# A change to a kernel

A Trainium2 kernel in raw Bass. Each change is traced through the code before it is run; then its result is given, and at the end why.

## The inputs

From the reference program:

~~~python
D_MODEL = 1024
BATCH = 1
SEQ = 2048
DEPTH = 1
DEC_BATCH = 8
DEC_SEQ = 4
PAST_LEN = 2048
PAGE_SIZE = 128
W_GROUP = D_MODEL // 4
D_MIX = 4 * W_GROUP
N_HEADS = 4
HEAD_DIM = W_GROUP // N_HEADS
N_IN_COLS = 9 * W_GROUP
CONV_A = 4
CONV_B = 3
RGLRU_C = 8.0
POOL_WINDOWS = (2, 4, 8, 16)
POOL_BUF = max(POOL_WINDOWS) - 1
POOL_GROUP = W_GROUP // len(POOL_WINDOWS)
D_FF = 4 * D_MODEL
Q_BLOCK = 128
SB_BIAS_INIT = -7.0
ALPHA = (2.0 * DEPTH) ** 0.25
BETA = (8.0 * DEPTH) ** -0.25
LN_EPS = 1e-5
kernel_name = "hybrid_parallel_heads_decode_step"
~~~

The reference program's inputs, by name, type and shape:

~~~text
x_prompt: float32 [1, 2048, 1024]
x_sample: float32 [8, 4, 1024]
cache_k: float32 [1, 160, 128, 4, 64]
cache_v: float32 [1, 160, 128, 4, 64]
state_rglru_h: float32 [1, 8, 256]
state_conv_a: float32 [1, 8, 3, 256]
state_conv_b: float32 [1, 8, 2, 256]
state_pool: float32 [1, 8, 15, 256]
page_table: int32 [8, 16]
ln_in_g: float32 [1024]
ln_in_b: float32 [1024]
w_in: float32 [1, 1024, 2304]
conv_a_w: float32 [1, 4, 256]
conv_a_b: float32 [1, 256]
lru_wa: float32 [1, 4, 64, 64]
lru_ba: float32 [1, 256]
lru_wx: float32 [1, 4, 64, 64]
lru_bx: float32 [1, 256]
lru_lambda: float32 [1, 256]
conv_b_w: float32 [1, 3, 256]
sb_bias: float32 [1, 4]
pool_w: float32 [1, 4, 64, 64]
pool_scale: float32 [1, 256]
w_out: float32 [1, 1024, 1024]
ln1_g: float32 [1, 1024]
ln1_b: float32 [1, 1024]
w_ff1: float32 [1, 1024, 4096]
w_ff2: float32 [1, 4096, 1024]
ln2_g: float32 [1, 1024]
ln2_b: float32 [1, 1024]
~~~

## The kernel

This version passes the check below. Parts that the changes do not touch are left out, as marked.

~~~python
from contextlib import ExitStack, contextmanager
import numpy as np
import concourse.bass as bass
from concourse import mybir
F32 = mybir.dt.float32
F32R = mybir.dt.float32r
I32 = mybir.dt.int32
ACT = mybir.ActivationFunctionType
ALU = mybir.AluOpType
P = 128
D = 1024
KT = D // P
SEQ = 2048
DECB, DECT = 8, 4
SMP = DECB * DECT
TOK = SEQ + SMP
BLK = 416
NB = TOK // BLK
ROW = 104
NR = BLK // ROW
NC_IN = 18
# ... lines 22 to 35 left out
HD = 64
NH = 4
PAGE = 128
NPG = 16
# ... lines 40 to 51 stand in the diff
K0 = AT[K, 0]
PCW, PCB, PBA, PBX, PLAM, PBW, PSC, PINV, NPV = 0, 4, 5, 6, 7, 8, 11, 12, 13
SO_H, SO_A, SO_B, SO_P = 0, 1 + DECB, 1 + DECB + BUFA * (1 + DECB), 1 + DECB + (BUFA + BUFB) * (1 + DECB)
SO_N = (1 + DECB) * (1 + BUFA + BUFB + BUFP)
NAT0 = NR
NATB = NAT0 + NR * NB
# ... lines 58 to 65 left out
def rev(ap):
    return ap[:, ::-1]
def groups_until(n):
    return sum(-(-(m % QT + 1) // 4) for m in range(n))
def build(nc, x_all, w_all, pvec, lnp, rows2, gates_a, gates_x, poolw, sbh, sbr, masks, ident_d, ck, cv, ptab,
          st_h, st_a, st_b, st_p, y_out, kv_out, so_out):
    ctx = ExitStack()
    with ctx:
        def sb(name, shape, dt=F32, stack=ctx):
            return stack.enter_context(nc.sbuf_tensor(name, shape, dt))
        def sem(name):
            return ctx.enter_context(nc.semaphore(name))
        proj_d = nc.dram_tensor("proj_scratch", (NC_IN, P, TOK), F32, kind="Internal").ap()
        x1_d = nc.dram_tensor("x1_scratch", (KT, P, TOK), F32, kind="Internal").ap()
        y_d = nc.dram_tensor("mixed_scratch", (KT, P, TOK), F32, kind="Internal").ap()
        vn_d = nc.dram_tensor("vnew_scratch", (SMP, 2 * P), F32, kind="Internal").ap()
        PS = ctx.enter_context(nc.psum_tensor("PS", [P, 8, 512], F32))
        ident = sb("ident", [P, P])
# ... lines 84 to 90 left out
        bias_h = sb("bias_h", [P, NH + 1])
        nbias_h = sb("nbias_h", [P, NH + 1])
# ... lines 93 to 101 left out
        with ExitStack() as e1:
            xh = sb("x_hi", [P, KT, TOK], F32R, e1)
            xl = sb("x_lo", [P, KT, TOK], F32R, e1)
            with ExitStack() as e:
                xin = sb("xin", [P, NR, D], F32, e)
                nat1 = sb("nat1", [P, NR, D], F32, e)
# ... lines 108 to 152 stand in the diff
        s_xin, s_t1st = sem("xin_in"), sem("x1_stored")
        s_ve, s_std, s_nmr = sem("var_made"), sem("std_made"), sem("nmr_made")
# ... lines 155 to 162 left out
        s_xc, s_gps, s_gev = sem("xc_made"), sem("gate_product_done"), sem("gate_evacuated")
        s_mxa, s_mxv = sem("mix_act_made"), sem("mix_dve_made")
        s_mst = [sem("ya_stored"), sem("yb_stored"), sem("yd_stored")]
# ... lines 166 to 169 left out
        s_pt = sem("page_table_in")
        s_kin = [sem(f"k_pages_in{n}") for n in range(RING)]
        s_ktr, s_kte, s_kmm = sem("k_transposed"), sem("kT_evacuated"), sem("k_product_done")
        s_zs, s_sns, s_zn = sem("z_sample_done"), sem("sn_sample_made"), sem("z_new_done")
        s_ws, s_wtr, s_wte = sem("w_sample_made"), sem("w_sample_transposed"), sem("wT_sample_made")
        s_vin = [sem(f"v_pages_in{n}") for n in range(RING)]
        s_vuse, s_vnuse = sem("v_pages_used"), sem("v_new_used")
        s_vnin = [sem("v_new_in0"), sem("v_new_in1")]
        s_vnt, s_vnat, s_vnst = sem("v_new_transposed"), sem("v_new_natural"), sem("v_new_stored")
        s_yse, s_yst = sem("yc_sample_made"), sem("yc_stored")
# ... lines 180 to 186 stand in the diff
        s_r, s_hh, s_hf, s_hl = sem("relu_made"), sem("h_hi_made"), sem("h_full_made"), sem("h_lo_made")
        s_fev = sem("mlp_evacuated")
        s_row, s_out, s_so = sem("row_scaled"), sem("y_stored"), sem("state_stored")
        s_rowfree = sem("nat3_free")
        def wait_apart(eng, sem, value):
            eng.wait_ge(sem, value)
            eng.nop(nofuse=True)
        class Tally:
            def __init__(self, eng, sem):
                self.eng, self.sem, self.base, self.n = eng, sem, 0, 0
            def up(self, ins):
                ins.then_inc(self.sem, 1)
# ... lines 199 to 212 left out
        def value_pages(eng, b, gs):
            for c in range(NPG // 4):
                ids = [eng.value_load(ptb[0:1, bass.ds(b * NPG + (c * 4 + g), 1)], min_val=0, max_val=cv.shape[0] - 1) for g in gs]
                eng.wait_ge(s_vuse, b * 4 + (c + 1))
                for g, page in zip(gs, ids):
                    eng.dma_start(vpg[:, c % RING, g, :], cv[bass.ds(page, 1)].rearrange("o p n -> p (o n)")).then_inc(
                        s_vin[c % RING], 16)
        block = ctx.enter_context(nc.Block())
        @block.sync
        def _(sp):
# ... lines 223 to 263 left out
            sp.dma_start(ptb[:, :], ptab).then_inc(s_pt, 16)
            for c in range(2):
                for n, (src, t) in enumerate(((proj_d, AT[Q, 0]), (kv_out, 0), (kv_out, 2))):
                    sp.dma_start(kqs[:, 2 * n + c, :], src[t + c, :, SEQ:TOK]).then_inc(s_kqs, 16)
            sp.wait_ge(s_pt, 16)
            with sp.Fori(0, NPG // 4) as c:
                for b in range(DECB):
                    ids = [sp.value_load(ptb[0:1, bass.ds(c * 4 + (b * NPG + g), 1)], min_val=0, max_val=ck.shape[0] - 1)
                           for g in range(4)]
                    sp.wait_ge(s_ktr, c * DECB + (b + 1))
                    for g in range(4):
                        sp.dma_start(kpg[:, b % RING, g, :], ck[bass.ds(ids[g], 1)].rearrange("o p n -> p (o n)")).then_inc(
                            s_kin[b % RING], 16)
# ... lines 277 to 301 stand in the diff
            def load_step(n, tile, u):
                sp.wait_ge(s_wl, n + (NC_IN - 1))
                load_raw(u, tile)
            W0 = NC_IN + PRO
            with sp.Fori(1, PRO // 2) as i:
                for u in range(2):
                    load_step(i * 2 + u, i * 2 + (NC_IN + u), u)
            with sp.Fori(0, NB - 1) as b:
                with sp.Fori(0, STEPS // 2) as i:
# ... lines 311 to 316 left out
            sp.wait_ge(s_out, 16 * NR * NB)
        @block.tensor
        def _(pe):
            def back(b, base, nat, ks=range(KT)):
                for k in ks:
                    if k >= 4:
                        pe.wait_ge(s_xf, b * KT + (base + k - 3))
                    for j in range(NR):
                        ins = pe.transpose(PS[:, 4 + k % 4, j * ROW:(j + 1) * ROW], nat[0:ROW, j, k * P:(k + 1) * P],
                                           ident[0:ROW, 0:ROW])
                    ins.then_inc(s_bt, 1)
            def step(slot, out, moving, first, last):
                for k in range(KT):
# ... lines 330 to 333 left out
                    ins = pe.matmul(out, w_l, mh, start=False, stop=(last and k == KT - 1))
# ... lines 335 to 351 left out
            mixed = 0
            def mixer_product(c, what):
                nonlocal mixed
                pe.wait_ge(s_xc, 2 * c + (1 if what < 2 else 2))
                src = mx[2] if what < 2 else mx[5]
                for a in range(0, TOK, CHW):
                    w = min(CHW, TOK - a)
                    if mixed >= 2:
                        pe.wait_ge(s_gev, mixed - 1)
                    pe.matmul(PS[:, 6 + mixed % 2, 0:w], gsel[:, c, what, :], src[:, a:a + w], start=True, stop=True).then_inc(s_gps, 1)
                    mixed += 1
            def qsel(b, h):
                return qbd[:, (2 * b + h) * P:(2 * b + h + 1) * P]
            def keys(c):
                for b in range(DECB + 1):
                    if b < DECB:
                        pe.wait_ge(s_kin[b % RING], c * (64 * DECB // RING) + 64 * (b // RING + 1))
                        pe.wait_ge(s_kte, c * DECB + (b + 1))
                        for h in range(2):
                            for g in range(4):
                                ins = pe.transpose(PS[:, 2 * (b % 2) + h, g * P:(g + 1) * P],
                                                   kpg[:, b % RING, g, h * P:(h + 1) * P], ident[:, :])
                        ins.then_inc(s_ktr, 1)
                    if b >= 1:
# ... lines 376 to 379 left out
                        for h in range(2):
                            ins = pe.matmul(PS[:, 4, :], qsel(d, h), kts[:, d % 2, h, :],
# ... lines 382 to 388 left out
            pe.sem_inc(s_vuse, RING)
            pe.sem_inc(s_kmm, 2)
            pe.sem_inc(s_sns, 1)
            for b in range(DECB):
                for h in range(2):
                    ins = pe.matmul(PS[:, 5, 0:DECT], qsel(b, h), kqs[:, 2 + h, b * DECT:(b + 1) * DECT],
                                    start=(b == 0 and h == 0), stop=(b == DECB - 1 and h == 1))
            ins.then_inc(s_zn, 1)
# ... lines 397 to 403 left out
            for what in (0, 1):
                mixer_product(1, what)
            keys(3)
            pe.wait_ge(s_ws, 1)
            for g in range(4):
                for j in range(4):
                    t = 4 * g + j
                    ins = pe.transpose(PS[:, g, j * P:(j + 1) * P], sS[:, t * P:(t + 1) * P], ident[:, :])
                ins.then_inc(s_wtr, 1)
# ... lines 413 to 436 stand in the diff
                    for j in range(4):
                        t = 4 * g + j
                        ins = pe.transpose(PS[:, 4 + g, j * P:(j + 1) * P], vT[:, t * P:(t + 1) * P], ident[:, :])
# ... lines 440 to 481 stand in the diff
            def weights(n):
                pe.wait_ge(s_wh, n + (NC_IN + 1))
                pe.wait_ge(s_wl, n + (NC_IN + 1))
            a_parts = lambda k: (ah[:, k, :], al[:, k, :])
            def out_proj(n, blk, before_first):
                pe.wait_ge(s_yh, blk * 2 + 2)
                pe.wait_ge(s_yl, blk * 2 + 2)
                for s in range(KT):
# ... lines 490 to 492 left out
                    else:
                        pe.wait_ge(s_oev, blk * KT + (s - 3))
                    step(s % 2, PS[:, s % 4, 0:BLK], a_parts, True, True).then_inc(s_step, 1)
            def ffn1(n, f, u):
                weights(n)
                pe.wait_ge(s_r, f + 1)
                step(u % 2, PS[:, u % 4, 0:BLK], a_parts, True, True).then_inc(s_step, 1)
# ... lines 500 to 510 left out
            def forward(src, lnb, j):
                pe.wait_ge(s_nat, lnb + (NATB + j - 1))
                for k in range(KT):
                    bank = 4 + 2 * (j % 2) + k // 4
                    ins = pe.transpose(PS[0:ROW, bank, (k % 4) * P:(k % 4 + 1) * P], src[:, k, j * ROW:(j + 1) * ROW], ident[:, :])
# ... lines 516 to 535 left out
            def iteration_tail(b, n):
# ... lines 537 to 559 left out
                for a in range(NN):
                    if a == 1:
                        pe.wait_ge(s_fev, b * (2 * KT) + (2 * KT + 4))
                    if 1 <= a <= NR:
                        forward(acc, ln2, a - 1)
# ... lines 565 to 570 stand in the diff
                forward(xr, 0, j)
            for q in range(4):
# ... lines 573 to 576 left out
            with pe.Fori(0, NB - 1) as b:
# ... lines 578 to 590 left out
        def _(act):
# ... lines 592 to 660 left out
            def new_scores():
                act.wait_ge(s_zn, 1)
                act.activation(sS[:, PAST:PAST + DECT], PS[:, 5, 0:DECT], ACT.Sigmoid, bias=bias_h[:, NH:NH + 1], scale=HD ** -0.5)
                act.activation(nS[:, PAST:PAST + DECT], PS[:, 5, 0:DECT], ACT.Sigmoid, bias=nbias_h[:, NH:NH + 1],
                               scale=-HD ** -0.5).then_inc(s_sns, 1)
            def keys(c):
                for b in range(DECB):
                    act.wait_ge(s_ktr, c * DECB + (b + RING + 1))
                    act.wait_ge(s_kmm, c * DECB + (b + 1))
                    act.activation(kts[:, b % 2, :, :], PS[:, 2 * (b % 2):2 * (b % 2) + 2, :], ACT.Copy).then_inc(s_kte, 1)
# ... lines 671 to 673 left out
                act.activation(nS[:, own_c], PS[:, 4, :], ACT.Sigmoid, bias=nbias_h[:, NH:NH + 1], scale=-HD ** -0.5).then_inc(s_sns, 1)
# ... lines 675 to 682 left out
            for g in range(4):
                act.wait_ge(s_wtr, g + 1)
# ... lines 685 to 730 stand in the diff
                act.wait_ge(s_step, n + 1)
                act.wait_ge(s_raw[u], n * 8 + (NC_IN + 4 - u) * 8)
                act.activation(wh[:, u, :], raw[:, u, :], ACT.Copy).then_inc(s_wh, 1)
            def cols(blk):
                return bass.ds(blk * BLK, BLK)
            def load_y(blk):
                act.dma_start(yin[:, :, :], y_d[:, :, cols(blk)].rearrange("k p t -> p k t")).then_inc(s_yin, 16)
            def load_x1(blk):
                act.dma_start(xr[:, :, :], x1_d[:, :, cols(blk)].rearrange("k p t -> p k t")).then_inc(s_x1in, 16)
            def split_y(blk):
                act.wait_ge(s_yin, blk * 16 + 16)
                for g in range(2):
                    act.activation(ah[:, 4 * g:4 * g + 4, :], yin[:, 4 * g:4 * g + 4, :], ACT.Copy).then_inc(s_yh, 1)
            def ln_std(lnb, j):
                act.wait_ge(s_ve, lnb + (NB + j + 1))
                act.activation(std[0:ROW, j:j + 1], var[0:ROW, j:j + 1], ACT.Sqrt).then_inc(s_std, 1)
            def ln_norm(lnb, j):
                act.wait_ge(s_nmr, lnb + (NB + j + 1))
                bank = 4 + 2 * (j % 2)
                norm(PS[0:ROW, bank:bank + 2, :].rearrange("p a b -> p (a b)"), nat3[0:ROW, j, :], j, j)
            def hidden_hi(f, at, u):
                act.wait_ge(s_hf, f + 1)
                act.activation(rbuf[:, u % 2, :], PS[:, u % 4, 0:BLK], ACT.Relu).then_inc(s_r, 1)
                wait_apart(act, s_r, f + 5)
                act.activation(tile_of(hh, at), rbuf[:, u % 2, :], ACT.Square).then_inc(s_hh, 1)
            def back_hi1(blk, q):
                back_hi(blk, NB * KT, xr, lambda k: ah[:, k, :], range(2 * q, 2 * q + 2))
            def norm1_task(blk, lnb, d):
                if 0 < d <= NR:
                    ln_norm(lnb, d - 1)
                if d < NR:
# ... lines 762 to 770 stand in the diff
                norm1_task(0, 0, d)
            for a in range(NN):
                hi_after(KT + a, a % 2)
                hidden_hi(a, a, a)
            def ffn_body(b, n):
                with act.Fori(0, (HF - NN) // 4) as i:
# ... lines 777 to 787 left out
            with act.Fori(0, NB - 1) as b:
                n = b * STEPS + PRO
                act.wait_ge(s_yl, b * 2 + 2)
                load_y(b + 1)
                part = ffn_body(b, n)
                next(part)
                act.wait_ge(s_fev, b * (2 * KT) + (KT + 4))
                load_x1(b + 1)
                next(part, None)
                split_y(b + 1)
                for s in range(SD_, SD2):
                    hi_after(n + s, s % 2)
                for d in range(SN_ - SD2):
                    hi_after(n + (SD2 + d), d % 2)
# ... lines 802 to 824 left out
        def _(dve):
# ... lines 826 to 829 left out
            def moments(srcs, width, seq):
                for j, src in enumerate(srcs):
                    for h in range(2):
                        ins = dve.bn_stats(bn[0:ROW, j, h, :], src[:, h * 512:(h + 1) * 512])
                own.up(ins)
                own.sync()
                for j in range(width):
                    ins = dve.bn_aggr(mv[0:ROW, j, :], bn[0:ROW, j, :, :])
# ... lines 838 to 923 left out
            for c in range(2):
# ... lines 925 to 988 left out
                for rows, t in ((low, lo_t), (high, hi_t)):
                    own.up(dve.scalar_tensor_tensor(out=mx[5][rows, 0:SEQ], in0=t[rows, BUFP:BUFP + SEQ], scalar=pv[rows, c, PINV:PINV + 1],
                                                    in1=mx[0][rows, BUFP:BUFP + SEQ], op0=ALU.mult, op1=ALU.subtract))
                    own.up(dve.scalar_tensor_tensor(out=s3(mx[5])[rows], in0=ext_of(t, BUFP)[rows][:, :, BUFP:], scalar=pv[rows, c, PINV:PINV + 1],
                                                    in1=ext[rows][:, :, BUFP:], op0=ALU.mult, op1=ALU.subtract))
                own.sync()
                cnt = lambda rows: mask[rows, DECT + 16 * c:DECT + 16 * c + 16]
                for rows, t in ((low, lo_t), (high, hi_t)):
                    own.up(dve.tensor_tensor(mx[5][rows, 0:16], t[rows, BUFP:BUFP + 16], cnt(rows), ALU.mult))
                own.sync()
# ... lines 999 to 1013 stand in the diff
                def result(n):
# ... lines 1015 to 1020 stand in the diff
                for n in range(2 * QT):
# ... lines 1022 to 1036 stand in the diff
            def lo_after(n, u):
                dve.wait_ge(s_step, n + 1)
                split_lo(u, n + (NC_IN + 3))
            def split_y(blk):
                dve.wait_ge(s_yin, blk * 16 + 16)
                for g in range(2):
                    dve.wait_ge(s_yh, blk * 2 + (g + 1))
                    dve.tensor_tensor(al[:, 4 * g:4 * g + 4, :], yin[:, 4 * g:4 * g + 4, :], ah[:, 4 * g:4 * g + 4, :].bitcast(F32),
                                      ALU.subtract).then_inc(s_yl, 1)
            def out_proj(n, blk):
                dve.wait_ge(s_x1in, blk * 16 + 16)
                for s in range(KT):
                    lo_after(n + s, s % 2)
                    dve.scalar_tensor_tensor(out=xr[:, s, :], in0=xr[:, s, :], scalar=ALPHA, in1=PS[:, s % 4, 0:BLK],
                                             op0=ALU.mult, op1=ALU.add).then_inc(s_oev, 1)
            def hidden_lo(f, at, u):
                dve.wait_ge(s_r, f + 5)
                dve.wait_ge(s_hl, f + 1)
                dve.tensor_tensor(hf[:, :], rbuf[:, u % 2, :], rbuf[:, u % 2, :], ALU.mult).then_inc(s_hf, 1)
                dve.wait_ge(s_hf, f + 3)
                dve.wait_ge(s_hh, f + 1)
                dve.tensor_tensor(tile_of(hl, at), hf[:, :], tile_of(hh, at).bitcast(F32), ALU.subtract).then_inc(s_hl, 1)
            def ln_var(lnb, j):
                dve.wait_ge(s_ft, lnb + (j + 1))
                bank = 4 + 2 * (j % 2)
                for h in range(2):
                    ins = dve.bn_stats(bn[0:ROW, j, h, :], PS[0:ROW, bank + h, :])
# ... lines 1064 to 1068 left out
            def ln_nmr(lnb, j):
# ... lines 1070 to 1072 left out
                dve.scalar_tensor_tensor(out=nmr[0:ROW, j:j + 1], in0=mv[0:ROW, j, 0:1], scalar=-1.0,
                                         in1=rstd[0:ROW, j:j + 1], op0=ALU.mult, op1=ALU.mult).then_inc(s_nmr, 1)
# ... lines 1075 to 1090 left out
            def ffn_body(b, n):
# ... lines 1092 to 1095 left out
                with dve.Fori(0, 2) as i:
# ... lines 1097 to 1100 left out
                with dve.Fori(0, HF // 4) as i:
                    for u in range(4):
                        lo_after(n + i * 4 + (SC_ + u), u % 2)
# ... lines 1104 to 1109 stand in the diff
                back_task(0, d)
            for a in range(NN):
                lo_after(KT + a, a % 2)
                hidden_lo(a, a, a)
            with own.loop(NB - 1, 24) as b:
                n = b * STEPS + PRO
                ffn_body(b, n)
                split_y(b + 1)
                for s in range(D1):
                    lo_after(n + (SD_ + s), s % 2)
                    if s % 2:
                        output(s // 2, s // 2, 1)
                out_proj(n + SE_, b + 1)
                for d in range(SN_ - SD2):
                    lo_after(n + (SD2 + d), d % 2)
                    if d % 2:
                        output((D1 + d) // 2, (D1 + d) // 2, 1)
# ... lines 1127 to 1144 left out
        def _(pool):
# ... lines 1146 to 1148 left out
            for c in range(2):
                if c:
                    pool.wait_ge(s_mfree, 3 * c)
                for dst, t in ((mx[0][:, BUFA:BUFA + SEQ], XA), (mx[1][:, 0:SEQ], GA)):
                    pool.dma_start(dst, proj_d[AT[t, c], :, 0:SEQ]).then_inc(s_mld[0], 16)
                pool.dma_start(ext_of(mx[0], BUFA)[:, :, BUFA:], new_of(proj_d[AT[XA, c]])).then_inc(s_mld[0], 16)
                pool.dma_start(ext_of(mx[0], BUFA)[:, :, 0:BUFA], st_a[c]).then_inc(s_mld[0], 16)
                pool.dma_start(mx[1][:, SEQ:TOK], proj_d[AT[GA, c], :, SEQ:TOK]).then_inc(s_mld[0], 16)
                pool.dma_start(hs[:, c, :], st_h[c]).then_inc(s_mld[0], 16)
                pool.wait_ge(s_mxv, 2 * c + 1)
                pool.dma_start(y_d[0 + c], mx[6][:, 0:TOK]).then_inc(s_mst[0], 16)
                pool.wait_ge(s_mfree, 3 * c + 1)
                pool.dma_start(mx[0][:, 0:TOK], proj_d[AT[XB, c]]).then_inc(s_mld[1], 16)
                pool.dma_start(mx[1][:, 0:TOK], proj_d[AT[GC, c]]).then_inc(s_mld[1], 16)
                pool.dma_start(mx[2][:, 0:TOK], proj_d[AT[GB, c]]).then_inc(s_mld[1], 16)
                pool.dma_start(ext_of(mx[3], BUFB)[:, :, 0:BUFB], st_b[c]).then_inc(s_mld[1], 16)
                pool.wait_ge(s_mxv, 2 * c + 2)
                pool.dma_start(y_d[2 + c], mx[4][:, 0:TOK]).then_inc(s_mst[1], 16)
                pool.wait_ge(s_mfree, 3 * c + 2)
                pool.dma_start(mx[0][:, BUFP:BUFP + SEQ], proj_d[AT[XP, c], :, 0:SEQ]).then_inc(s_mld[2], 16)
                pool.dma_start(ext_of(mx[0], BUFP)[:, :, BUFP:], new_of(proj_d[AT[XP, c]])).then_inc(s_mld[2], 16)
                pool.dma_start(ext_of(mx[0], BUFP)[:, :, 0:BUFP], st_p[c]).then_inc(s_mld[2], 16)
                pool.wait_ge(s_mxa, c + 1)
                pool.dma_start(y_d[6 + c], mx[6][:, 0:TOK]).then_inc(s_mst[2], 16)
            pool.wait_ge(s_mfree, 6)
            pool.dma_start(so_out, so[:, :, :]).then_inc(s_so, 16)
            with pool.Fori(0, 2) as hp:
                for n in range(2 * QT):
# ... lines 1177 to 1186 stand in the diff
                    pool.wait_ge(s_nat, lnb + (NATB + j + 1))
                    row = nat3[0:ROW, j, :]
                    own.op(pool.tensor_tensor(row, row, gb2[0:ROW, 0, :], ALU.mult))
                    pool.tensor_tensor(row, row, gb2[0:ROW, 1, :], ALU.add).then_inc(s_row, 1)
                    pool.wait_ge(s_row, b * NR + (j + 1))
                    pool.dma_start(y_out[bass.ds(b * BLK + j * ROW, ROW)], row).then_inc(s_out, 16)
                pool.wait_ge(s_out, b * (16 * NR) + 16 * NR)
                pool.sem_inc(s_rowfree, 1)
# ... lines 1195 to 1260 left out
~~~

## The check

Each version is built for the chip and then run in the instruction-level simulator with its race detector on. The run must end, and the outputs must be finite and agree with the reference within bounds. A version can fail by a data race, a semaphore race, a deadlock, NaN or inf, wrong values, a read of memory that it has not written, or a refusal by the build. The simulator fills memory that was never written with NaN and refuses most reads of bytes that still belong to an earlier tile. The race detector takes semaphore waits and drains, with what follows from them, as order. Queue order serves between TensorE's matmuls and transposes, except in the row-tile case below; on another engine it does not order a compute instruction's write after an earlier compute instruction's read, whatever the distance. It also counts as data races, when nothing orders them, two engines on one PSUM bank and 32-partition quadrant, reads included; two matmuls from different row tiles of one tiling mode into one bank and quadrant; and two Pool instructions in which different Q7 cores both read or both write the same 16 partitions, the cores being counted from each operand's start partition. A wait on an engine's compute instruction covers its earlier compute instructions. Most reads of SBUF or PSUM bytes last written under another tensor's name are refused, padding included.

## Change 1, to the kernel above

~~~diff
--- before.py
+++ after.py
@@ -40,12 +40,15 @@
 PAST = NPG * PAGE
 RING = 4
 QT = SEQ // P
+AHEAD = 2
+ZB = 3
 CHW = 512
 ALPHA = 2.0 ** 0.25
 EPS = 1e-5
 RC = 8.0
 BUFA, BUFB, BUFP = 3, 2, 15
 WINDOWS = (2, 4, 8, 16)
+BEHIND_PA = 6144
 XA, GA, XB, GB, GC, Q, K, V, XP = range(9)
 ORDER = [(g, c) for g in (XA, GA, XB, GC, GB, XP, K, V, Q) for c in (0, 1)]
 AT = {gc: n for n, gc in enumerate(ORDER)}
@@ -108,45 +111,47 @@
                 t1 = sb("t1", [P, KT, BLK], F32, e)
             with ExitStack() as e:
                 stage = sb("stage", [P, 2, TOK], F32, e)
-        with ExitStack() as e:
-            MW = SEQ + BUFP + DECB * (BUFP + DECT)
-            mx = [sb(f"mx{n}", [P, MW], F32, e) for n in range(8)]
-            qbd = sb("qbd", [P, 2368], F32, e)
-            kqs = sb("kqs", [P, 6, SMP], F32, e)
-            kpg = sb("kpg", [P, RING, 4, 2 * P], F32, e)
-            kts = sb("kts", [P, 2, 2, CHW], F32, e)
-            vpg = sb("vpg", [P, RING, 4, 2 * P], F32, e)
-            vnew = sb("vnew", [DECT, 2, 2 * P], F32, e)
-            vnat = sb("vnat", [SMP, 2 * P], F32, e)
-            sS = sb("sS", [P, PAST + DECT], F32, e)
-            nS = sb("nS", [P, PAST + DECT], F32, e)
-            pS = sb("pS", [P, PAST + DECT + 1], F32, e)
-            wtS = sb("wtS", [P, NPG, P], F32, e)
-            wtN = sb("wtN", [DECT, P], F32, e)
-            ycs = sb("ycs", [P, 2, SMP], F32, e)
-            ptb = sb("ptb", [1, DECB * NPG], I32, e)
-        with ExitStack() as e:
-            qT = sb("qT", [P, SEQ], F32, e)
-            kT = sb("kT", [P, SEQ], F32, e)
-            vT = sb("vT", [P, SEQ], F32, e)
-            vN = sb("vN", [P, QT, P], F32, e)
-            sP = sb("sP", [P, 2, SEQ], F32, e)
-            nP = sb("nP", [P, 2, SEQ], F32, e)
-            pP = sb("pP", [P, SEQ + 1], F32, e)
-            wtP = sb("wtP", [P, 2, CHW], F32, e)
-            ycT = sb("ycT", [P, SEQ], F32, e)
+        with ExitStack() as e2:
+            vpg = sb("vpg", [P, RING, 4, 2 * P], F32, e2)
+            vnew = sb("vnew", [DECT, 2, 2 * P], F32, e2)
+            wtS = sb("wtS", [P, NPG, P], F32, e2)
+            wtN = sb("wtN", [DECT, P], F32, e2)
+            ycs = sb("ycs", [P, 2, SMP], F32, e2)
+            ptb = sb("ptb", [1, DECB * NPG], I32, e2)
+            with ExitStack() as e:
+                MW = SEQ + BUFP + DECB * (BUFP + DECT)
+                mx = [sb(f"mx{n}", [P, MW], F32, e) for n in range(8)]
+                qbd = sb("qbd", [P, 2368], F32, e)
+                kqs = sb("kqs", [P, 6, SMP], F32, e)
+                kpg = sb("kpg", [P, RING, 4, 2 * P], F32, e)
+                kts = sb("kts", [P, 2, 2, CHW], F32, e)
+                vnat = sb("vnat", [SMP, 2 * P], F32, e)
+                sS = sb("sS", [P, PAST + DECT], F32, e)
+                nS = sb("nS", [P, PAST + DECT], F32, e)
+                pS = sb("pS", [P, PAST + DECT + 1], F32, e)
+            with ExitStack() as e:
+                qT = sb("qT", [P, SEQ], F32, e)
+                kT = sb("kT", [P, SEQ], F32, e)
+                vN = sb("vN", [P, QT, P], F32, e)
+                sP = sb("sP", [P, AHEAD + 1, SEQ], F32, e)
+                nP = sb("nP", [P, AHEAD + 1, SEQ], F32, e)
+                pP = sb("pP", [P, SEQ + 1], F32, e)
+                wtP = sb("wtP", [P, 2, CHW], F32, e)
+                ycT = sb("ycT", [P, SEQ], F32, e)
+                vT = sP[:, AHEAD, :]
         with ExitStack() as e:
             hh = sb("h_hi", [P, HF, BLK], F32R, e)
             hl = sb("h_lo", [P, HF, BLK], F32R, e)
+            acc = sb("mlp_sum", [P, KT, BLK], F32, e)
+            nat3 = sb("nat3", [P, NR, D], F32, e)
+            rbuf = sb("rbuf", [P, 2, BLK], F32, e)
+            hf = sb("hf", [P, BLK], F32, e)
+            gb2 = sb("gb2", [P, 2, D], F32, e)
+            sb("behind_pa", [P, BEHIND_PA], F32, e)
             ah = sb("a_hi", [P, KT, BLK], F32R, e)
             al = sb("a_lo", [P, KT, BLK], F32R, e)
             xr = sb("x_residual", [P, KT, BLK], F32, e)
-            acc = sb("mlp_sum", [P, KT, BLK], F32, e)
-            nat3 = sb("nat3", [P, NR, D], F32, e)
             yin = sb("y_block", [P, KT, BLK], F32, e)
-            rbuf = sb("rbuf", [P, 2, BLK], F32, e)
-            hf = sb("hf", [P, BLK], F32, e)
-            gb2 = sb("gb2", [P, 2, D], F32, e)
         s_const = sem("const_in")
         s_raw = [sem("raw_in0"), sem("raw_in1")]
         s_wh, s_wl = sem("w_hi_made"), sem("w_lo_made")
@@ -180,7 +185,7 @@
         s_qkv, s_pair, s_vtr, s_vnp = sem("qkv_in"), sem("pair_done"), sem("v_transposed"), sem("v_natural")
         s_z, s_sn, s_msk, s_w = sem("z_done"), sem("sn_made"), sem("diag_masked"), sem("w_made")
         s_tr, s_wt, s_av, s_yc = sem("w_transposed"), sem("wT_made"), sem("av_group_done"), sem("yc_made")
-        s_ycs = sem("yc_prompt_stored")
+        s_yc0, s_ycs = sem("yc_first_columns_stored"), sem("yc_prompt_stored")
         s_yin, s_x1in = sem("y_in"), sem("x1_in")
         s_yh, s_yl = sem("y_hi_made"), sem("y_lo_made")
         s_step, s_oev, s_ft = sem("step_done"), sem("outproj_evacuated"), sem("forward_transposed")
@@ -277,25 +282,29 @@
             sp.wait_ge(s_vnat, 2)
             sp.dma_start(vn_d, vnat[:, :]).then_inc(s_vnst, 16)
             sp.wait_ge(s_vnst, 16)
-            with sp.Fori(0, DECB // 2) as i:
-                for u in range(2):
-                    sp.wait_ge(s_vnuse, i * 2 + (u + 1))
-                    sp.dma_start(vnew[:, u, :], vn_d[bass.ds(i * (2 * DECT) + u * DECT, DECT)]).then_inc(s_vnin[u], 16)
-                    value_pages(sp, i * 2 + u, (0, 1))
+            for m in s_mst:
+                sp.wait_ge(m, 32)
+            sp.wait_ge(s_so, 16)
+            sp.wait_ge(s_wte, 5)
+            with sp.Fori(0, 2) as hp:
+                sp.wait_ge(s_pair, hp + 1)
+                sp.dma_start(vT, kv_out[bass.ds(hp + 2, 1), :, 0:SEQ].rearrange("o p t -> p (o t)")).then_inc(s_qkv, 16)
+                sp.dma_start(qT[:, :], proj_d[bass.ds(hp + AT[Q, 0], 1), :, 0:SEQ].rearrange("o p t -> p (o t)")).then_inc(s_qkv, 16)
+                sp.dma_start(kT[:, :], kv_out[bass.ds(hp, 1), :, 0:SEQ].rearrange("o p t -> p (o t)")).then_inc(s_qkv, 16)
+                with sp.Fori(0, DECB // 4) as i:
+                    for u in range(2):
+                        b = hp * (DECB // 2) + i * 2 + u
+                        sp.wait_ge(s_vnuse, b + 1)
+                        sp.dma_start(vnew[:, u, :], vn_d[bass.ds(b * DECT, DECT)]).then_inc(s_vnin[u], 16)
+                        value_pages(sp, b, range(4))
+                y_pair = y_d[bass.ds(hp + 4, 1)].rearrange("o p t -> p (o t)")
+                sp.wait_ge(s_yc, hp * 32 + (QT + 4))
+                sp.dma_start(y_pair[:, 0:CHW], ycT[:, 0:CHW]).then_inc(s_yc0, 16)
+                sp.wait_ge(s_yc, hp * 32 + 32)
+                sp.dma_start(y_pair[:, CHW:SEQ], ycT[:, CHW:SEQ]).then_inc(s_ycs, 16)
             sp.wait_ge(s_yse, 4)
             for c in range(2):
                 sp.dma_start(y_d[4 + c, :, SEQ:TOK], ycs[:, c, :]).then_inc(s_yst, 16)
-            sp.wait_ge(s_yst, 32)
-            for m in s_mst:
-                sp.wait_ge(m, 32)
-            sp.wait_ge(s_so, 16)
-            with sp.Fori(0, 2) as hp:
-                sp.wait_ge(s_pair, hp + 1)
-                sp.dma_start(qT[:, :], proj_d[bass.ds(hp + AT[Q, 0], 1), :, 0:SEQ].rearrange("o p t -> p (o t)")).then_inc(s_qkv, 16)
-                sp.dma_start(kT[:, :], kv_out[bass.ds(hp, 1), :, 0:SEQ].rearrange("o p t -> p (o t)")).then_inc(s_qkv, 16)
-                sp.dma_start(vT[:, :], kv_out[bass.ds(hp + 2, 1), :, 0:SEQ].rearrange("o p t -> p (o t)")).then_inc(s_qkv, 16)
-                sp.wait_ge(s_yc, hp * 32 + 32)
-                sp.dma_start(y_d[bass.ds(hp + 4, 1), :, 0:SEQ].rearrange("o p t -> p (o t)"), ycT[:, :]).then_inc(s_ycs, 16)
             sp.wait_ge(s_pair, 3)
             sp.wait_ge(s_ycs, 48)
             const(gb2[:, :, :], rows2)
@@ -413,24 +422,23 @@
             pe.wait_ge(s_sns, 6)
             pe.transpose(PS[0:DECT, 5, 0:P], sS[:, PAST:PAST + DECT], ident[:, :]).then_inc(s_wtr, 1)
             pe.wait_ge(s_wte, 5)
-            with pe.Fori(0, DECB // 2) as i:
-                for u in range(2):
-                    for c in range(4):
-                        pe.wait_ge(s_vin[c % RING], i * 128 + 64 * (u + 1))
-                        for g in range(4):
-                            for h in range(2):
-                                ins = pe.matmul(PS[:, h, bass.ds(i * 16 + u * 8, 8)], vpg[:, c % RING, g, h * P:(h + 1) * P],
-                                                wtS[:, 4 * c + g, bass.ds(i * 32 + (16 * u + 8 * h), 8)],
-                                                start=(c == 0 and g == 0), stop=False)
-                        ins.then_inc(s_vuse, 1)
-                    pe.wait_ge(s_vnin[u], i * 16 + 16)
+            mixer_product(1, 2)
+            pe.wait_ge(s_gev, mixed)
+            def sample_values(hp, m):
+                k, c = divmod(m, 4)
+                out = lambda h: PS[:, ZB, bass.ds(hp * 32 + (64 * h + 8 * k), 8)]
+                col = lambda h: bass.ds(hp * 64 + (16 * k + 8 * h), 8)
+                pe.wait_ge(s_vin[c], hp * 256 + 64 * (k + 1))
+                for g in range(4):
                     for h in range(2):
-                        ins = pe.matmul(PS[:, h, bass.ds(i * 16 + u * 8, 8)], vnew[:, u, h * P:(h + 1) * P],
-                                        wtN[:, bass.ds(i * 32 + (16 * u + 8 * h), 8)], start=False, stop=True)
+                        ins = pe.matmul(out(h), vpg[:, c, g, h * P:(h + 1) * P], wtS[:, 4 * c + g, col(h)],
+                                        start=(c == 0 and g == 0 and h == 0), stop=False)
+                ins.then_inc(s_vuse, 1)
+                if c == 3:
+                    pe.wait_ge(s_vnin[k % 2], hp * 32 + 16 * (k // 2 + 1))
+                    for h in range(2):
+                        ins = pe.matmul(out(h), vnew[:, k % 2, h * P:(h + 1) * P], wtN[:, col(h)], start=False, stop=(h == 1))
                     ins.then_inc(s_vnuse, 1)
-            mixer_product(1, 2)
-            pe.wait_ge(s_yse, 4)
-            pe.wait_ge(s_gev, mixed)
             with pe.Fori(0, 2) as hp:
                 pe.wait_ge(s_qkv, hp * 48 + 48)
                 for g in range(4):
@@ -440,42 +448,49 @@
                     ins.then_inc(s_vtr, 1)
                 pe.wait_ge(s_vnp, hp * 4 + 4)
                 cc = tg = 0
-                def scores(n):
+                def chunks(n):
+                    W = (n % QT + 1) * P
+                    return [(a, min(CHW, W - a)) for a in range(0, W, CHW)] if n < 2 * QT else []
+                def scores(n, a, w):
                     nonlocal cc
                     hl_, qt = divmod(n, QT)
                     rows = slice(HD * hl_, HD * hl_ + HD)
-                    W = (qt + 1) * P
-                    for a in range(0, W, CHW):
-                        w = min(CHW, W - a)
-                        if cc >= 4:
-                            pe.wait_ge(s_sn, hp * 80 + (cc - 3))
-                        pe.matmul(PS[:, cc % 4, 0:w], qT[rows, qt * P:(qt + 1) * P], kT[rows, a:a + w],
-                                  start=True, stop=True).then_inc(s_z, 1)
-                        cc += 1
-                scores(0)
+                    if cc >= ZB:
+                        pe.wait_ge(s_sn, hp * 80 + (cc - ZB + 1))
+                    pe.matmul(PS[:, cc % ZB, 0:w], qT[rows, qt * P:(qt + 1) * P], kT[rows, a:a + w],
+                              start=True, stop=True).then_inc(s_z, 1)
+                    cc += 1
+                for n in range(AHEAD):
+                    for a, w in chunks(n):
+                        scores(n, a, w)
                 for n in range(2 * QT):
-                    if n + 1 < 2 * QT:
-                        scores(n + 1)
                     hl_, qt = divmod(n, QT)
                     pe.wait_ge(s_w, hp * 32 + (n + 2))
                     if n >= 2:
                         pe.wait_ge(s_yc, hp * 32 + (n - 1))
                     groups = [list(range(a, min(a + 4, qt + 1))) for a in range(0, qt + 1, 4)]
+                    ahead = chunks(n + AHEAD)
                     def values(g, at):
                         pe.wait_ge(s_wt, hp * 80 + (at + 1))
                         for j, t in enumerate(groups[g]):
                             ins = pe.matmul(PS[HD * hl_:HD * hl_ + HD, 6 + n % 2, 0:P], vN[:, t, HD * hl_:HD * hl_ + HD],
                                             wtP[:, at % 2, j * P:(j + 1) * P], start=(t == 0), stop=(t == qt))
                         ins.then_inc(s_av, 1)
-                    for g, ts in enumerate(groups):
-                        if tg >= 2:
-                            pe.wait_ge(s_wt, hp * 80 + (tg - 1))
-                        for j, t in enumerate(ts):
-                            ins = pe.transpose(PS[:, 4 + tg % 2, j * P:(j + 1) * P], sP[:, n % 2, t * P:(t + 1) * P], ident[:, :])
-                        ins.then_inc(s_tr, 1)
-                        if g:
-                            values(g - 1, tg - 1)
-                        tg += 1
+                    for g in range(max(len(groups), len(ahead))):
+                        if g < len(groups):
+                            if tg >= 2:
+                                pe.wait_ge(s_wt, hp * 80 + (tg - 1))
+                            for j, t in enumerate(groups[g]):
+                                ins = pe.transpose(PS[:, 4 + tg % 2, j * P:(j + 1) * P], sP[:, n % (AHEAD + 1), t * P:(t + 1) * P],
+                                                   ident[:, :])
+                            ins.then_inc(s_tr, 1)
+                            tg += 1
+                        if g < len(ahead):
+                            scores(n + AHEAD, *ahead[g])
+                        if 0 < g < len(groups):
+                            values(g - 1, tg - 2)
+                    if n % 2 == 0:
+                        sample_values(hp, n // 2)
                     values(len(groups) - 1, tg - 1)
                 pe.wait_ge(s_yc, hp * 32 + 32)
                 pe.sem_inc(s_pair, 1)
@@ -565,6 +580,7 @@
                     if a < 4:
                         pe.wait_ge(s_fev, b * (2 * KT) + (KT + a + 9))
                     ffn1(n + (SN_ + a), b * FT + (FT + a), a)
+            pe.wait_ge(s_yse, 4)
             out_proj(0, 0, lambda s: None)
             pe.wait_ge(s_oev, KT)
             for j in range(NR):
@@ -685,46 +701,41 @@
                 act.activation(wtS[:, 4 * g:4 * g + 4, :].rearrange("p a b -> p (a b)"), PS[:, g, :], ACT.Copy).then_inc(s_wte, 1)
             act.wait_ge(s_wtr, 5)
             act.activation(wtN[:, :], PS[0:DECT, 5, 0:P], ACT.Copy).then_inc(s_wte, 1)
-            act.wait_ge(s_pt, 16)
-            with act.Fori(0, DECB) as b:
-                value_pages(act, b, (2, 3))
             pooled(1)
             with act.Fori(0, 2) as hp:
                 for g in range(4):
                     act.wait_ge(s_vtr, hp * 4 + (g + 1))
                     act.activation(vN[:, 4 * g:4 * g + 4, :].rearrange("p a b -> p (a b)"), PS[:, 4 + g, :], ACT.Copy).then_inc(s_vnp, 1)
                 cc = tg = 0
-                def sig(n):
+                def chunks(n):
+                    W = (n % QT + 1) * P
+                    return [(a, min(CHW, W - a)) for a in range(0, W, CHW)] if n < 2 * QT else []
+                def sig(n, a, w):
                     nonlocal cc
-                    hl_, qt = divmod(n, QT)
-                    W = (qt + 1) * P
-                    if n >= 2:
-                        act.wait_ge(s_tr, hp * 80 + groups_until(n - 1))
-                    for a in range(0, W, CHW):
-                        w = min(CHW, W - a)
-                        wait_apart(act, s_z, hp * 80 + (cc + 1))
-                        act.activation(sP[:, n % 2, a:a + w], PS[:, cc % 4, 0:w], ACT.Sigmoid, scale=HD ** -0.5,
-                                       bias=bias_h[:, bass.ds(hp * 2 + hl_, 1)])
-                        act.activation(nP[:, n % 2, a:a + w], PS[:, cc % 4, 0:w], ACT.Sigmoid, scale=-HD ** -0.5,
-                                       bias=nbias_h[:, bass.ds(hp * 2 + hl_, 1)]).then_inc(s_sn, 1)
-                        cc += 1
-                sig(0)
+                    if n > AHEAD and a == 0:
+                        act.wait_ge(s_tr, hp * 80 + groups_until(n - AHEAD))
+                    wait_apart(act, s_z, hp * 80 + (cc + 1))
+                    act.activation(sP[:, n % (AHEAD + 1), a:a + w], PS[:, cc % ZB, 0:w], ACT.Sigmoid, scale=HD ** -0.5,
+                                   bias=bias_h[:, bass.ds(hp * 2 + n // QT, 1)])
+                    act.activation(nP[:, n % (AHEAD + 1), a:a + w], PS[:, cc % ZB, 0:w], ACT.Sigmoid, scale=-HD ** -0.5,
+                                   bias=nbias_h[:, bass.ds(hp * 2 + n // QT, 1)]).then_inc(s_sn, 1)
+                    cc += 1
+                for n in range(AHEAD):
+                    for a, w in chunks(n):
+                        sig(n, a, w)
                 for n in range(2 * QT):
-                    if n + 1 < 2 * QT:
-                        sig(n + 1)
                     qt = n % QT
-                    for a in range(0, qt + 1, 4):
-                        w = min(4, qt + 1 - a) * P
-                        act.wait_ge(s_tr, hp * 80 + (tg + 1))
-                        if tg >= 2:
-                            act.wait_ge(s_av, hp * 80 + (tg - 1))
-                        act.activation(wtP[:, tg % 2, 0:w], PS[:, 4 + tg % 2, 0:w], ACT.Copy).then_inc(s_wt, 1)
-                        tg += 1
-            act.wait_ge(s_pair, 3)
-            act.wait_ge(s_ycs, 48)
-            act.wait_ge(s_yst, 32)
-            for m in s_mst:
-                act.wait_ge(m, 32)
+                    ahead = chunks(n + AHEAD)
+                    for g in range(max(qt // 4 + 1, len(ahead))):
+                        if g <= qt // 4:
+                            w = min(4, qt + 1 - 4 * g) * P
+                            act.wait_ge(s_tr, hp * 80 + (tg + 1))
+                            if tg >= 2:
+                                act.wait_ge(s_av, hp * 80 + (tg - 1))
+                            act.activation(wtP[:, tg % 2, 0:w], PS[:, 4 + tg % 2, 0:w], ACT.Copy).then_inc(s_wt, 1)
+                            tg += 1
+                        if g < len(ahead):
+                            sig(n + AHEAD, *ahead[g])
             act.sem_inc(s_r, 4)
             act.sem_inc(s_rowfree, 1)
             def hi_after(n, u):
@@ -762,9 +773,12 @@
                     ln_std(lnb, d)
                 if 5 <= d < 9:
                     back_hi1(blk, d - 5)
-            load_y(0)
-            load_x1(0)
             split_y(0)
+            act.wait_ge(s_pair, 3)
+            act.wait_ge(s_ycs, 48)
+            act.wait_ge(s_yst, 32)
+            for m in s_mst:
+                act.wait_ge(m, 32)
             for s in range(KT):
                 hi_after(s, s % 2)
             for d in range(9):
@@ -999,15 +1013,11 @@
                 op(dve.tensor_tensor(mx[5][:, 0:16], mx[5][:, 0:16], mx[0][:, BUFP:BUFP + 16], ALU.subtract))
                 dve.sem_inc(s_xc, 1)
                 dve.sem_inc(s_mfree, 1)
-            dve.wait_ge(s_vnuse, DECB + 2)
-            for h in range(NH):
-                rows = slice(HD * (h % 2), HD * (h % 2) + HD)
-                src = PS[rows, h // 2, 0:DECB * 8].rearrange("p (b s) -> p b s", s=8)[:, :, DECT * (h % 2):DECT * (h % 2) + DECT]
-                dve.tensor_copy(ycs[rows, h // 2, :].rearrange("p (b t) -> p b t", b=DECB), src).then_inc(s_yse, 1)
-            dve.wait_ge(s_yst, 32)
+            dve.wait_ge(s_wte, 5)
             for m in s_mst:
                 dve.wait_ge(m, 32)
             op(dve.memset(pP[:, SEQ:SEQ + 1], 1.0))
+            dve.sem_inc(s_yc0, 16)
             dve.sem_inc(s_ycs, 16)
             dve.sem_inc(s_w, 1)
             with dve.Fori(0, 2) as hp:
@@ -1015,6 +1025,7 @@
                     hl_, qt = divmod(n, QT)
                     rows = slice(HD * hl_, HD * hl_ + HD)
                     if n == 0:
+                        dve.wait_ge(s_yc0, hp * 16 + 16)
                         dve.wait_ge(s_ycs, hp * 16 + 16)
                     dve.wait_ge(s_av, hp * 80 + groups_until(n + 1))
                     dve.tensor_copy(ycT[rows, qt * P:(qt + 1) * P], PS[rows, 6 + n % 2, 0:P]).then_inc(s_yc, 1)
@@ -1022,15 +1033,18 @@
                     W = (n % QT + 1) * P
                     dve.wait_ge(s_msk, hp * 32 + (n + 1))
                     dve.wait_ge(s_w, hp * 32 + (n + 1))
-                    dve.tensor_tensor_scan(rev(pP[:, SEQ - W:SEQ]), rev(nP[:, n % 2, 0:W]), rev(nP[:, n % 2, 0:W]), 1.0,
+                    dve.tensor_tensor_scan(rev(pP[:, SEQ - W:SEQ]), rev(nP[:, n % (AHEAD + 1), 0:W]), rev(nP[:, n % (AHEAD + 1), 0:W]), 1.0,
                                            ALU.mult, ALU.bypass).then_inc(s_scan, 1)
                     dve.wait_ge(s_scan, hp * 32 + (n + 1))
-                    dve.tensor_tensor(sP[:, n % 2, 0:W], sP[:, n % 2, 0:W], pP[:, SEQ - W + 1:SEQ + 1], ALU.mult).then_inc(s_w, 1)
+                    dve.tensor_tensor(sP[:, n % (AHEAD + 1), 0:W], sP[:, n % (AHEAD + 1), 0:W], pP[:, SEQ - W + 1:SEQ + 1], ALU.mult).then_inc(s_w, 1)
                     if n >= 1:
                         result(n - 1)
                 result(2 * QT - 1)
-            dve.wait_ge(s_pair, 3)
-            dve.wait_ge(s_ycs, 48)
+            dve.wait_ge(s_vnuse, DECB + 2)
+            for h in range(NH):
+                rows = slice(HD * (h % 2), HD * (h % 2) + HD)
+                src = PS[rows, ZB, 64 * (h // 2):64 * (h // 2) + DECB * 8].rearrange("p (b s) -> p b s", s=8)[:, :, DECT * (h % 2):DECT * (h % 2) + DECT]
+                dve.tensor_copy(ycs[rows, h // 2, :].rearrange("p (b t) -> p b t", b=DECB), src).then_inc(s_yse, 1)
             dve.sem_inc(s_hf, 2)
             dve.sem_inc(s_fev, 4)
             dve.sem_inc(s_hl, 1)
@@ -1104,6 +1118,8 @@
                         hidden_lo(b * FT + i * 4 + (HF + u), i * 4 + u, u)
                 dve.wait_ge(s_fev, b * (2 * KT) + (KT + 4))
             split_y(0)
+            dve.wait_ge(s_pair, 3)
+            dve.wait_ge(s_ycs, 48)
             out_proj(0, 0)
             for d in range(9):
                 norm_task(0, d)
@@ -1177,10 +1193,15 @@
                     W = (n % QT + 1) * P
                     wait_apart(pool, s_sn, hp * 80 + groups_until(n + 1))
                     for t, fill in ((sP, 0.0), (nP, 1.0)):
-                        diag = t[:, n % 2, W - P:W]
+                        diag = t[:, n % (AHEAD + 1), W - P:W]
                         ins = pool.affine_select(out=diag, in_=diag, compare_op=ALU.is_gt, fill=fill, base=0,
                                                  pattern=[[-1, P]], channel_multiplier=1)
                     ins.then_inc(s_msk, 1)
+            pool.wait_ge(s_yc0, 48)
+            for m in s_mst:
+                pool.wait_ge(m, 32)
+            pool.dma_start(yin[:, :, :], y_d[:, :, 0:BLK].rearrange("k p t -> p k t")).then_inc(s_yin, 16)
+            pool.dma_start(xr[:, :, :], x1_d[:, :, 0:BLK].rearrange("k p t -> p k t")).then_inc(s_x1in, 16)
             pool.wait_ge(s_const, CONST_ALL + 16)
             def store_rows(b, lnb):
                 for j in range(NR):
~~~

### Trace

1. Hunks in order.
- Constants: `AHEAD = 2`, `ZB = 3`, `BEHIND_PA = 6144`.
- SBUF: an outer stack `e2` (vpg, vnew, wtS, wtN, ycs, ptb) lies under both the mixer and prompt stacks. `sP` and `nP` get 3 slots, and `vT` becomes `sP[:, 2, :]`. The MLP stack is reordered, with a filler before `ah`, `al`, `xr`, `yin`.
- Semaphore: new `s_yc0`.
- SP: value-page loads move into the `hp` loop, and the ycT store splits at column 512.
- PE: sample values go to bank 3 inside the prompt loop, and scores rotate over banks 0 to 2.
- PE tail: `s_yse` wait before `out_proj(0, ...)`.
- ACT: page loads dropped, sigmoid interleaved, and `split_y(0)` placed ahead of the `s_pair`/`s_ycs` waits.
- DVE: ycs copies come after the loop, and `split_y(0)` precedes the `s_pair`/`s_ycs` waits.
- Pool: loads `yin` and `xr` after `s_yc0` 48.

2. Sample value ring. Does SP's page stream match PE? For hp=0, b runs 0..3 and each c adds 64 to `s_vin[c]`. PE waits `hp * 256 + 64 * (k + 1)`: 64 for k=0, 256 for k=3, and 512 for hp=1, k=3. SP waits `b * 4 + (c + 1)` on `s_vuse`, primed with 4. At b=3, c=3 it needs 16, so 12 uses, which exist after m=11 (n=22). For `vnew`, hp=1 k=3 waits 32+32=64 on slot 1, which has four loads (b=1,3,5,7). The counts agree.

3. Can SP block the loop? SP leaves the b loop before waiting `s_yc` for hp*32+20 and then hp*32+32. DVE needs `s_yc0` 16 at hp=0, n=0, given by its own `sem_inc`. At hp=1 it needs 32, given by the first-column store of pair 0. `s_ycs` likewise reaches 32. SP's next load needs `s_pair` 2, which PE gives after `s_yc` 32. No cycle.

4. Bank 3. `start=(c == 0 and g == 0 and h == 0)` clears the has_written bits of the whole bank. The Trainium skill (PSUM page) says the bits clear but the data stay, so earlier samples' finished columns survive and h=1's first write overwrites. Columns are 64h+8k+32hp: last h=1, k=3, hp=1 is 120..127, and DVE reads 64*(h//2)+8b. Scores use 0..2, transposes 4 and 5, values 6 and 7, and vT transposes 4..7, so bank 3 is separate. `out_proj` reaches bank 3 only after `pe.wait_ge(s_yse, 4)`.

5. Score banks. At cc=3 PE waits `s_sn` for 1, then cc-2, so bank cc%3 was evacuated. PE issues n=0,1, then n+2 in chunks alternating with transpose groups, and ACT mirrors this order. At n=2, ACT copies wtP group 0, then does sig(4, 0, 512), needing `groups_until(2)` = 2 transposes, already issued. At n=30 and 31, `chunks` returns an empty list, matching on both sides. At qt=15 followed by qt=1, or qt=14 by qt=0, `max(len(groups), len(ahead))` handles unequal lengths. Closed.

6. Third slot and vT. Could sig(2) overwrite vT before PE transposes it? ACT first passes `s_vtr, hp * 4 + (g + 1)` for all four g, so the transposes have read slot 2. At hp=1 the vT load waits `s_pair` 2, after every yc of pair 0. Slots 0 and 1 are rewritten by ACT only after it waited for all 80 `s_tr`, and sP's transposes follow `s_w`, hence the nP scans. Closed.

7. Space under the new layout, bytes per partition from the common base.
- `e2`: 16384+2048+8192+512+256+512 = 27904.
- Mixer stack: MW=2215, mx 70880; with qbd 9472, kqs 768, kpg 16384, kts 8192, vnat 1024, sS 8208, nS 8208, pS 8212 it is 131348; end 159252.
- Prompt stack: 8192*3 + 24576*2 + 8196 + 4096 = 86020, so `ycT` occupies 27904+86020 = 113924 up to 122116.
- MLP stack: DVE's second-half loop takes `HF // 4` trips of 4 from `HF + u`, so FT = 2*HF. D_FF/128 = 32 gives HF=16. hh and hl 26624 each, acc 13312, nat3 16384, rbuf 3328, hf 1664, gb2 8192 sum to 96128. The filler adds 24576, so `ah` starts at 120704, `al` 134016, `xr` 147328, `yin` 160640, end 173952.
The earlier x stack with xh and xl alone is 133120, plus xin, nat1 and t1 46080 = 179200 before anything unseen, so the MLP end is no new peak.

8. Does the filler clear the prompt stack? `ah` begins at 120704 but `ycT` ends at 122116. 1412 bytes overlap: `ycT` columns 1695..2047 (353 floats) are the first 353 floats of `ah[:, 0, :]`. Padding of `pP` to a 32-byte multiple would only enlarge this. `al`, `xr` and `yin` lie beyond the prompt stack; `yin` is also beyond the mixer's 159252, and `xr` overlies mixer bytes.

9. Is some wait holding the write of `ah` back? ACT runs `act.sem_inc(s_r, 4)`, `act.sem_inc(s_rowfree, 1)`, then `split_y(0)`: `act.wait_ge(s_yin, blk * 16 + 16)` and an activation into `ah[:, 0:4, :]`. `s_yin` comes from Pool's load, behind `pool.wait_ge(s_yc0, 48)`, every `s_mst` 32, and Pool's prior masks. `s_yc0` gets 16 from DVE and 16 per pair; pair 1's store waits `s_yc` for 32+20=52. That covers results up to n=19 of pair 1. Not covered are n=20..31, including n=29,30,31, which write `ycT[64:128, 1664:2048]`.

10. ACT's own history. Its last loop item is the wtP copy for tg=79 at hp=1. `s_tr` 160 follows `s_w` for n=31, and `s_av` covers through tg=77. The final values product, DVE's `result(31)` and SP's DMA of `ycT[:, CHW:SEQ]` (after `s_yc` 64) all come later, some depending on that very copy. The waits `act.wait_ge(s_pair, 3)` and `act.wait_ge(s_ycs, 48)` stand after `split_y(0)`. Nothing orders the write of `ah` against DVE's write of ycT columns 1920..2047 or the store's read of 1695..2047.

11. Remaining: DVE's early `split_y(0)` writes `al` at 134016, clear of the prompt. Pool's `xr` load covers old mixer bytes after the `s_mst` waits. The y_d block uses columns 0:416, inside the stored 512. `out_proj` on DVE follows `s_ycs` 48. No other fault in these.

12. Weighing: the counts and PSUM banks hold. The filler is 1412 bytes short, and the only fences for those bytes come after the write. The missing order exists on every schedule. The overwritten bytes could also be stored as wrong values or refused as another tensor's bytes, but the unordered accesses of ACT against DVE and the DMA should be reported first. A data race is expected.

Verdict before the run: it fails with a data race (chance of passing: 6 in 100).

### Result

The version failed with a data race.

~~~text
RaceCondition: Single-core race (core 0)
WRITE(a_hi) without proper synchronization with prior op WRITE(ycT) which is DVE instruction #506, but this WRITE is only synchronized with DVE instructions through #505.
Prior Instruction I-11210 : DVE TensorCopy wait:S[av_group_done]>=R[DVE_tmp_11207] out=[dt.float32@ycT_set+132864:[[2048, 64], [1, 128]]] in=[dt.float32@PS_set+265216:[[4096, 64], [1, 128]]]  update:S[yc_made]++1
Current Instruction I-9108 : ACT Activation wait:S[y_in]>=16 out=[dt.float32r@a_hi_set:[[3328, 128], [1, 1664]]] in=[dt.float32@y_block_set:[[3328, 128], [1, 1664]], 0, 1, 0] func=ActivationFunctionType.Copy  update:S[y_hi_made]++1
~~~

## Trying a fix

Steps 8 to 10 found this: `ah` starts below the end of `ycT`. DVE instruction #506 is the prior write; its `ycT_set+132864` is partition 64, column 1792, hence `result(30)`. I-9108 is ACT's `split_y(0)`. A larger `BEHIND_PA` keeps that split early.

~~~diff
--- before.py
+++ after.py
@@ -49,5 +49,5 @@
 BUFA, BUFB, BUFP = 3, 2, 15
 WINDOWS = (2, 4, 8, 16)
-BEHIND_PA = 6144
+BEHIND_PA = 6656
 XA, GA, XB, GB, GC, Q, K, V, XP = range(9)
 ORDER = [(g, c) for g in (XA, GA, XB, GC, GB, XP, K, V, Q) for c in (0, 1)]
~~~

`ah` moves from 120704 to 122752, past `ycT`'s end at 122116, or 122144 with `pP` padded. `yin` starts at 162688, still beyond the mixer, and the stack ends at 176000, below the earlier 179200. The early writes by ACT, DVE and Pool then miss the prompt tensors. `ah` now also overlies `vnat` and some of `sS`, whose uses precede the `s_yc0` waits. The remaining risk is a second fault that this race hid. Chance of passing: 88 in 100.

The patched version stopped with an error in the simulator.

~~~text
RuntimeError: Attempt to update semaphore #181 y_in but it's being used by a software dma
~~~

### A second try, on top of the first

The run no longer shows the `ycT` and `a_hi` race, so the first cause held; a second fault that it hid now shows. Change 1 moved the block 0 loads to Pool, whose DMAs are software ones, but left `.then_inc(s_yin, 16)` on them. ACT's `load_y(b + 1)` adds to the same `y_in` from a hardware queue. That is the update the message most likely refuses, since it comes after the Pool load. `s_x1in` has the same slip through `load_x1(b + 1)`. Repair: Pool's two loads raise a semaphore of their own. Pool waits for its full 32, then adds 16 to each old semaphore with `sem_inc`, so every later count stays. DVE already primes `s_ycs` that way before SP's DMAs. Moving the loads to SP or ACT would hold them behind that engine's other work.

~~~diff
--- before.py
+++ after.py
@@ -188,4 +188,5 @@
         s_yc0, s_ycs = sem("yc_first_columns_stored"), sem("yc_prompt_stored")
         s_yin, s_x1in = sem("y_in"), sem("x1_in")
+        s_blk0 = sem("block0_in")
         s_yh, s_yl = sem("y_hi_made"), sem("y_lo_made")
         s_step, s_oev, s_ft = sem("step_done"), sem("outproj_evacuated"), sem("forward_transposed")
@@ -1201,6 +1202,9 @@
             for m in s_mst:
                 pool.wait_ge(m, 32)
-            pool.dma_start(yin[:, :, :], y_d[:, :, 0:BLK].rearrange("k p t -> p k t")).then_inc(s_yin, 16)
-            pool.dma_start(xr[:, :, :], x1_d[:, :, 0:BLK].rearrange("k p t -> p k t")).then_inc(s_x1in, 16)
+            pool.dma_start(yin[:, :, :], y_d[:, :, 0:BLK].rearrange("k p t -> p k t")).then_inc(s_blk0, 16)
+            pool.dma_start(xr[:, :, :], x1_d[:, :, 0:BLK].rearrange("k p t -> p k t")).then_inc(s_blk0, 16)
+            pool.wait_ge(s_blk0, 32)
+            pool.sem_inc(s_x1in, 16)
+            pool.sem_inc(s_yin, 16)
             pool.wait_ge(s_const, CONST_ALL + 16)
             def store_rows(b, lnb):
~~~

No printed DMA of another engine raises the new semaphore, and 32 is both loads in full. `split_y(0)` and `out_proj(0, 0)` still see 16, block 1 still sees 32, and ACT's later loads follow Pool's increments through its `s_yin` wait. Pool's added wait depends on nothing downstream, so no cycle arises. One more semaphore should fit. The risk is a third fault in the MLP part, which the stopped run may not have reached. Chance of passing: 84 in 100.

The patched version passed the check.

The run confirms that both stops are gone, in the simulator only, since the patched version was not run on a chip. Both faults are cured and the early splits stay. The patch gives up a little overlap: `s_yin` is raised only after the `xr` load as well, so `split_y(0)` waits for both. The run does not show whether a semaphore for each load would pass. `BEHIND_PA` is still a hand-set number. In the first try, "`ah` now also overlies `vnat`" is not quite right: before the patch `ah` ran from 120704 to 134016 and already covered the start of `vnat`, at 133600 without padding. New are the rest of `vnat` and part of `sS`.

## Why change 1 failed

Two tensors in different stacks may share bytes only if the last use of one is ordered before the first write of the other. Before the change, ACT's waits on `s_pair` and `s_ycs` stood ahead of `split_y(0)` and kept this order. With the split moved early, only the distance in bytes can protect `ycT`.

The second rule concerns `s_yin` and `s_x1in`: the simulator refuses an update from elsewhere to a semaphore that a software DMA uses. Before the change ACT issued all these loads, so neither semaphore had a Pool DMA on it. The `sem_inc` on each is accepted because no software DMA uses it any more.

The code settles that a chip could be harmed by the overlap: late `ycT` results can overwrite `ah`, and SP's store can send `ah` data to `y_d`. The Trainium skill's overview calls unsynchronised access to the same memory a real hazard. No run shows what a chip would do with the shared semaphores.

The trace in hindsight. Steps 7 to 10 decided the first stop, and their byte totals recount correctly.

Step 10 is too narrow: "DVE's write of ycT columns 1920..2047" should be 1792..2047. ACT's last fences reach the n=31 `s_w` multiply and, through PE's `s_yc` wait of 62, only `result(29)`. `result(30)` is issued after that multiply.

Step 9 is too wide: "Not covered are n=20..31" should be n=28..31. Pool's masks wait for `s_sn` 160, and ACT gives its last `sig(31)` chunk only after the `s_tr` of n=29, whose transposes follow PE's `s_yc` wait of 60.

Step 11's "No other fault in these" missed one. The trace followed the count of `s_yin` but did not ask which kind of DMA raises it: Pool's first load is a software one, and ACT's later loads are not. The same holds for `s_x1in`.

The patched version passed with the value ring, bank 3 and the score banks unchanged, which agrees with steps 2 to 6.

To carry over. When a change starts a buffer's first write before the previous phase ends, add up both stacks in bytes and compare that buffer's byte range with the range of every tensor still live. Then follow the waits to the last writer and the last store, counting instructions issued after the one the fence covers. When a DMA moves to Pool, also list every other update of its semaphore. Software DMAs may share one, as Pool's two loads share `s_blk0`, but another engine's hardware DMA should not raise it too.
